# A change to a kernel

A Trainium2 kernel in Tile. Each change is traced through the code before it is run; then its result is given, and at the end why.

## The inputs

From the reference program:

~~~python
D_MODEL = 1024
BATCH = 1
SEQ = 1024
DEPTH = 1
DEC_BATCH = 1
DEC_SEQ = 32
PAST_LEN = 1024
CHUNK = 64
D_MIX = D_MODEL
D_CONV = D_MIX // 2
CONV_WIDTH = 31
CONV_BUF = CONV_WIDTH - 1
D_HGRN = D_MIX - D_CONV
HGRN_HEADS = 4
HGRN_DK = D_HGRN // HGRN_HEADS
HGRN_DV = D_HGRN // HGRN_HEADS
D_IN = 2 * D_CONV + 4 * D_HGRN
SPLITS = (D_CONV, 2 * D_CONV, 2 * D_CONV + D_HGRN, 2 * D_CONV + 2 * D_HGRN, 2 * D_CONV + 3 * D_HGRN)
N_MEM = 256
MEM_HEADS = 4
MEM_HEAD_DIM = D_MODEL // MEM_HEADS
D_FF = 2816
EPS = 1e-6
kernel_name = 'hymba_conformer_hgrn2_streaming_step'
_first_inputs = setup_inputs
~~~

The reference program's inputs, by name, type and shape:

~~~text
x_prompt: float32 [1, 1024, 1024]
x_sample: float32 [1, 32, 1024]
mem_prompt: float32 [1, 256, 1024]
state_conv: float32 [1, 1, 30, 512]
state_hgrn: float32 [1, 1, 4, 128, 128]
cache_mem_k: float32 [1, 1, 256, 4, 256]
cache_mem_v: float32 [1, 1, 256, 4, 256]
ffn1_norm: float32 [1, 1024]
ffn1_w_gate: float32 [1, 1024, 2816]
ffn1_w_up: float32 [1, 1024, 2816]
ffn1_w_down: float32 [1, 2816, 1024]
mix_norm: float32 [1, 1024]
w_in: float32 [1, 1024, 3072]
conv_dw: float32 [1, 31, 512]
conv_dw_b: float32 [1, 512]
conv_ln_g: float32 [1, 512]
conv_ln_b: float32 [1, 512]
hgrn_lb: float32 [2, 512]
hgrn_norm: float32 [1, 4, 128]
w_out: float32 [1, 1024, 1024]
mem_norm: float32 [1, 1024]
mem_wk: float32 [1, 1024, 1024]
mem_wv: float32 [1, 1024, 1024]
xattn_norm: float32 [1, 1024]
xattn_wq: float32 [1, 1024, 1024]
xattn_wo: float32 [1, 1024, 1024]
ffn2_norm: float32 [1, 1024]
ffn2_w_gate: float32 [1, 1024, 2816]
ffn2_w_up: float32 [1, 1024, 2816]
ffn2_w_down: float32 [1, 2816, 1024]
final_norm: float32 [1024]
~~~

## The kernel

This version passes the check below. Parts that the changes do not touch are left out, as marked.

~~~python
from contextlib import ExitStack
import concourse.bass as bass
import concourse.tile as tile
from concourse import mybir
from concourse.masks import make_identity
from concourse._compat import with_exitstack
F32 = mybir.dt.float32
F32R = mybir.dt.float32r
I32 = mybir.dt.int32
AF = mybir.ActivationFunctionType
ALU = mybir.AluOpType
AX = mybir.AxisListType
PSUM = bass.MemoryType.PSUM
DRAM = bass.MemoryType.DRAM
P = 128
D = 1024
KT = D // P
NP = 1024
NS = 32
T = NP + NS
DFF = 2816
NF = DFF // P
FC = 4
NH = 4
HD = 256
NM = 256
CW = 31
CB = CW - 1
DC = 512
NCT = DC // P
UX = CB + NP + CB + NS
YX = UX - CB
EPS = 1e-6
BLK = ((0, 384), (384, 384), (768, 288))
LOOK = 2
RATE_CONV = 0.85
RATE_HEAD = 0.9
LN_STEP = 4
RATE_LAST = 1.4
LAG = 2
ORDERED = {mybir.EngineType.DVE, mybir.EngineType.PE}
@with_exitstack
def trunk(ctx: ExitStack, tc: tile.TileContext, a: dict, o: list):
    nc = tc.nc
    act, dve, pool, pe = nc.scalar, nc.vector, nc.gpsimd, nc.tensor
    (y_p, y_s, ncv_p, nhg_p, nmk, nmv, ncv_s, nhg_s) = o
    const = ctx.enter_context(tc.tile_pool(name="const", bufs=1))
    apool = ctx.enter_context(tc.tile_pool(name="apool", bufs=1))
    wpool = ctx.enter_context(tc.tile_pool(name="wpool", bufs=3))
    ps = ctx.enter_context(tc.tile_pool(name="ps", bufs=8, space=PSUM))
    dram = ctx.enter_context(tc.tile_pool(name="dram", bufs=1, space=DRAM))
    def bank(name):
        return ps.tile([P, 512], F32, tag="ps", name=name)
    ident = const.tile([P, P], F32, name="ident")
    make_identity(nc, ident)
    ones = const.tile([P, P], F32, name="ones")
    dve.memset(ones, 1.0)
    eps_t = const.tile([P, 1], F32, name="eps_t")
    dve.memset(eps_t, EPS)
    A = apool.tile([P, 2, KT, T], F32R, tag="A", name="A")
    r_t = const.tile([P, T], F32, name="r_t")
    def f32(ap):
        return ap.bitcast(F32)
    rows = [("ffn1_norm", 8), ("mix_norm", 8), ("xattn_norm", 8), ("ffn2_norm", 8), ("final_norm", 8),
            ("mem_norm", 8), ("conv_dw_b", 4), ("conv_ln_g", 4), ("conv_ln_b", 4), ("hgrn_lb", 8), ("hgrn_norm", 4)]
    nrow = sum(n for _, n in rows)
    vecs = const.tile([P, nrow], F32, name="vecs")
    dwc = const.tile([P, CW * NCT], F32, name="dwc")
    col = {nm: sum(n for _, n in rows[:i]) for i, (nm, _) in enumerate(rows)}
    lb = const.tile([P, NH], F32, name="lb")
    oml = const.tile([P, NH], F32, name="oml")
    noml = const.tile([P, NH], F32, name="noml")
    def vec_rows(t, r0, part):
        for nm, n in part:
            src = a[nm]
            if len(src.shape) == 3:
                src = src.rearrange("a b c -> (a b c)")
            elif len(src.shape) == 2:
                src = src.rearrange("a b -> (a b)")
            nc.sync.dma_start(out=t[r0:r0 + n, :], in_=src.rearrange("(r p) -> r p", p=P))
            r0 += n
    def vec_cols(t, c0, n):
        pv = bank("pv")
        pe.transpose(pv[:, :n], t, ident[:n, :n])
        dve.tensor_copy(vecs[:, c0:c0 + n], pv[:, :n])
    def other_vectors(sp):
        n0 = rows[0][1]
        vrow = sp.tile([nrow - n0, P], F32, name="vrow")
        vec_rows(vrow, 0, rows[1:])
        drow = sp.tile([CW * NCT, P], F32, name="drow")
        nc.sync.dma_start(out=drow, in_=a["conv_dw"].rearrange("a k (c p) -> (a k c) p", p=P))
        yield
        vec_cols(vrow, n0, nrow - n0)
        pd = bank("pd")
        pe.transpose(pd[:, :CW * NCT], drow, ident[:CW * NCT, :CW * NCT])
        dve.tensor_copy(dwc, pd[:, :CW * NCT])
        yield
        l0 = vecs[:, col["hgrn_lb"]:col["hgrn_lb"] + 4]
        l1 = vecs[:, col["hgrn_lb"] + 4:col["hgrn_lb"] + 8]
        mx = sp.tile([P, 4], F32, name="mx")
        dd = sp.tile([P, 2, 4], F32, name="dd")
        dve.tensor_tensor(mx, l0, l1, ALU.max)
        dve.tensor_tensor(dd[:, 0, :], l0, mx, ALU.subtract)
        dve.tensor_tensor(dd[:, 1, :], l1, mx, ALU.subtract)
        act.activation(dd, dd, AF.Exp)
        dve.tensor_tensor(mx, dd[:, 0, :], dd[:, 1, :], ALU.add)
        dve.reciprocal(mx, mx)
        dve.tensor_tensor(lb, dd[:, 0, :], mx, ALU.mult)
        dve.tensor_scalar(noml, lb, 1.0, None, ALU.subtract)
        dve.tensor_scalar(oml, noml, -1.0, None, ALU.mult)
        yield
    def gcol(nm, i):
        c = col[nm] + i
        return vecs[:, c:c + 1]
    units = []
    def unit(src, d1):
        units.append((src, d1))
        return len(units) - 1
    wraw, wsplit = {}, {}
    state = {"dma": 0, "split": 0}
    def fetch():
        j = state["dma"]
        src, d1 = units[j]
        t = wpool.tile([P, 1024], F32, tag="wraw", name=f"wraw{j}")
        w = src.shape[1] * src.shape[2]
        nc.sync.dma_start(out=t[:, :w].rearrange("p (a b) -> p a b", a=d1), in_=src)
        wraw[j] = t
        state["dma"] += 1
    def advance(i):
        while state["dma"] < min(i + LOOK + 2, len(units)):
            fetch()
            if state["dma"] - state["split"] > 1:
                split()
        while state["split"] < min(i + LOOK + 1, len(units)):
            split()
    def split(into=None):
        j = state["split"]
        if j not in wraw:
            fetch()
        t = wraw.pop(j)
        d1 = units[j][1]
        if into is None:
            hi = wpool.tile([P, 1024], F32R, tag="whi", name=f"whi{j}")
            lo = wpool.tile([P, 1024], F32R, tag="wlo", name=f"wlo{j}")
        else:
            both = into.tile([P, 2, 1024], F32R, tag="A", name=f"w{j}")
            hi, lo = both[:, 0, :], both[:, 1, :]
        act.activation(hi, t, AF.Copy)
        dve.tensor_tensor(lo, t, f32(hi), ALU.subtract)
        wsplit[j] = (hi.rearrange("p (a b) -> p a b", a=d1), lo.rearrange("p (a b) -> p a b", a=d1))
        state["split"] += 1
    def mm3(outs, lh, ll, rh, rl, start, stop):
        n = len(outs)
        for b in range(n):
            pe.matmul(outs[b], lh, rh[b], start=start, stop=False)
            pe.matmul(outs[b], lh, rl[b], start=False, stop=False)
        for b in range(n):
            pe.matmul(outs[b], ll, rh[b], start=False, stop=stop)
    side = []
    def bg(gen, rate=1.0, start=False):
        job = [gen, rate, 0.0]
        if start:
            next(gen)
        side.append(job)
        return job
    def tick():
        for job in list(side):
            job[2] += job[1]
            while job[2] >= 1.0:
                job[2] -= 1.0
                try:
                    next(job[0])
                except StopIteration:
                    side.remove(job)
                    break
    def drain(job):
        if job in side:
            for _ in job[0]:
                pass
            side.remove(job)
    def chain(*gens):
        for g in gens:
            yield from g
    def chain_after(job, gen):
        while job in side:
            yield
        yield from gen
    def proj_steps(w, mcol, rhs, ks, name, by_block=False):
        hi, lo = w
        pt = [bank(f"{name}_{b}") for b in range(3)]
        outs = [pt[b][:, :BLK[b][1]] for b in range(3)]
        def steps():
            for bs in ((0,), (1,), (2,)) if by_block else ((0, 1, 2),):
                for i, (kw, kx) in enumerate(ks):
                    rr = [rhs(kx, b) for b in bs]
                    mm3([outs[b] for b in bs], hi[:, kw, mcol:mcol + P], lo[:, kw, mcol:mcol + P],
                        [x[0] for x in rr], [x[1] for x in rr], i == 0, i == len(ks) - 1)
                    yield
        return outs, steps()
    def finish(pj):
        for _ in pj[1]:
            tick()
        return pj[0]
    def proj(*args, **kw):
        return finish(proj_steps(*args, **kw))
    def w_of(i):
        advance(i)
        return wsplit.pop(i)
    def w_now(i):
        while state["split"] <= i:
            split()
        return wsplit.pop(i)
    def a_rhs(k, b):
        c0, n = BLK[b]
        return A[:, 0, k, c0:c0 + n], A[:, 1, k, c0:c0 + n]
    ALLK = [(k, k) for k in range(KT)]
    def cols(b):
        return slice(BLK[b][0], BLK[b][0] + BLK[b][1])
    def split_to(hi, lo, src, g=None):
        if g is None:
            act.activation(hi, src, AF.Copy)
            dve.tensor_tensor(lo, src, f32(hi), ALU.subtract)
        else:
            act.activation(hi, src, AF.Copy, scale=g)
            dve.scalar_tensor_tensor(lo, src, g, f32(hi), ALU.mult, ALU.subtract)
    def split_x(x, m, nm, sl=slice(0, T)):
        split_to(A[:, 0, m, sl], A[:, 1, m, sl], x[:, m, sl], gcol(nm, m))
    def sum_sq(npool, x, m, tag="sq"):
        if m == 0:
            act.activation(r_t, x[:, m, :], AF.Square)
        else:
            sq = npool.tile([P, T], F32, tag=tag, name="sq", bufs=1)
            act.activation(sq, x[:, m, :], AF.Square)
            dve.tensor_tensor(r_t, r_t, sq, ALU.add)
    def rsqrt(r, v, s):
        dve.tensor_scalar(r.bitcast(I32), v.bitcast(I32), -0.5, float(0x5F3759DF), ALU.mult, ALU.add)
        for _ in range(3):
            dve.tensor_tensor(s, r, r, ALU.mult)
            dve.scalar_tensor_tensor(s, s, -0.5, v, ALU.mult, ALU.mult)
            dve.scalar_tensor_tensor(r, s, 1.5, r, ALU.add, ALU.mult)
    def col_sums(src, width, pc, c0=0):
        offs = [o for o in range(0, width - P + 1, P)] + ([width - P] if width % P else [])
        for j, o in enumerate(offs):
            pe.matmul(pc[:, c0 + j:c0 + j + 1], src[:, o:o + P], ones[:, 0:1], start=True, stop=True)
        return offs
    def col_root(pc, m, n):
        cv = const.tile([P, 3, 9], F32, tag="cv", name="cv", bufs=1)
        dve.tensor_scalar(cv[:, 0, :m], pc[:, :m], 1.0 / n, EPS, ALU.mult, ALU.add)
        rsqrt(cv[:, 1, :m], cv[:, 0, :m], cv[:, 2, :m])
        return [cv[:, 1, j:j + 1] for j in range(m)]
    def diags(cs, c0, w):
        out, at_ = [], c0
        for c, o in cs:
            if o + P <= at_ or o >= c0 + w:
                continue
            skip, n = at_ - o, min(o + P, c0 + w) - at_
            dg = const.tile([P, P], F32, tag="dg", name="dg", bufs=3)
            dve.tensor_scalar(dg, ident, c, None, ALU.mult)
            out.append((dg[:, skip:skip + n], at_ - c0, n))
            at_ += n
        return out
    def rows_of(dgs, w):
        pr = bank("pr")
        for dg, o, n in dgs:
            pe.matmul(pr[:, o:o + n], ones, dg, start=True, stop=True)
        return pr[:, :w]
    def spread(cs, c0, w):
        return rows_of(diags(cs, c0, w), w)
    def norm_root():
        pc = bank("pc")
        offs = col_sums(r_t, T, pc)
        cs = list(zip(col_root(pc, len(offs), D), offs))
        yield
        yield
        for c0, w in BLK:
            act.activation(r_t[:, c0:c0 + w], spread(cs, c0, w), AF.Copy)
            yield
    def kp(w, c0, n):
        return w[0].rearrange("(k p) n -> p k n", p=P)[:, :, c0:c0 + n]
    chunks = [(0, NF % FC)] if NF % FC else []
    while chunks[-1][0] + chunks[-1][1] < NF:
        chunks.append((chunks[-1][0] + chunks[-1][1], FC))
    def ffn_units(pre):
        plan = []
        for c0, n in chunks:
            gu = [(unit(kp(a[pre + "_w_gate"], f * P, P), KT), unit(kp(a[pre + "_w_up"], f * P, P), KT))
                  for f in range(c0, c0 + n)]
            wd = a[pre + "_w_down"][0][c0 * P:(c0 + n) * P, :].rearrange("(k p) n -> p k n", p=P)
            w = 1024 // n
            dn = [unit(wd[:, :, j * w:(j + 1) * w], n) for j in range((D + w - 1) // w)]
            plan.append((c0, n, gu, dn, w // P))
        return plan
    plan1 = ffn_units("ffn1")
    u_mem = {}
    for nm in ("mem_wk", "mem_wv"):
        wv = a[nm][0].rearrange("(k p) n -> p k n", p=P)
        for c in range(2):
            u_mem[nm, c] = [unit(wv[:, 2 * q:2 * q + 2, c * 512:(c + 1) * 512], 2) for q in range(4)]
    u_conv = [(unit(kp(a["w_in"], DC + c * P, P), KT), unit(kp(a["w_in"], c * P, P), KT)) for c in range(NCT)]
    HO = {"q": 2 * DC, "f": 3 * DC, "i": 4 * DC, "g": 5 * DC}
    u_head = [{kd: unit(kp(a["w_in"], HO[kd] + h * P, P), KT) for kd in "fqig"} for h in range(NH)]
    u_out = [unit(kp(a["w_out"], m * P, P), KT) for m in range(KT)]
    u_q = {}
    u_wo = {}
    def q_units(h):
        u_q[h] = [unit(kp(a["xattn_wq"], h * HD + j * P, P), KT) for j in range(2)]
    def wo_units(h):
        wv = a["xattn_wo"][0][h * HD:(h + 1) * HD, :].rearrange("(k p) n -> p k n", p=P)
        u_wo[h] = [unit(wv[:, :, j * 512:(j + 1) * 512], 2) for j in range(2)]
    q_units(0)
    for h in range(NH):
        if h:
            wo_units(h - 1)
        if h + 1 < NH:
            q_units(h + 1)
    wo_units(NH - 1)
    plan2 = ffn_units("ffn2")
    def hidden(fp, h, j, pg, pu):
        for b in range(3):
            w = BLK[b][1]
            t1 = fp.tile([P, 384], F32, tag="t1", name="t1", bufs=2)
            t2 = fp.tile([P, 384], F32, tag="t2", name="t2", bufs=2)
            dve.tensor_tensor(t1[:, :w], pg[b], r_t[:, cols(b)], ALU.mult)
            act.activation(t1[:, :w], t1[:, :w], AF.Silu)
            dve.tensor_tensor(t2[:, :w], pu[b], r_t[:, cols(b)], ALU.mult)
            dve.tensor_tensor(t2[:, :w], t1[:, :w], t2[:, :w], ALU.mult)
            split_to(h[:, 0, j, cols(b)], h[:, 1, j, cols(b)], t2[:, :w])
    def ffn_up(plan, ci, fp, first=None, job=None, start=None):
        c0, n, gu, dn, mper = plan[ci]
        h = fp.tile([P, 2, FC, T], F32R, tag="h", name="h", bufs=1)
        for j in range(n):
            gi, ui = gu[j]
            if j == 0 and start is not None:
                pg, pu = start(gi, ui)
            else:
                pg = finish(first) if j == 0 and first is not None else proj(w_of(gi), 0, a_rhs, ALLK, "pg")
                pu = proj(w_of(ui), 0, a_rhs, ALLK, "pu")
            drain(job)
            hidden(fp, h, j, pg, pu)
        return h
    class Ahead:
        def __init__(self, u, name, m0):
            self.u, self.name, self.m0, self.pj, self.done = u, name, m0, None, 0
        def made(self, m):
            if m < self.m0:
                return
            if self.pj is None:
                self.pj = proj_steps(w_of(self.u), 0, a_rhs, ALLK, self.name)
            while self.done < m:
                next(self.pj[1])
                self.done += 1
    def ffn_down(plan, ci, h, x, last=None):
        c0, n, gu, dn, mper = plan[ci]
        def h_rhs(k, b):
            return h[:, 0, k, cols(b)], h[:, 1, k, cols(b)]
        for ji, di in enumerate(dn):
            w = w_of(di)
            for jm in range(mper):
                m = ji * mper + jm
                pd = proj(w, jm * P, h_rhs, [(k, k) for k in range(n)], "pdn")
                for b in range(3):
                    dve.scalar_tensor_tensor(x[:, m, cols(b)], pd[b], 0.5, x[:, m, cols(b)], ALU.mult, ALU.add)
                if last is not None:
                    last(m)
    xd = dram.tile([KT, P, T], F32, name="xd")
    xs1 = ExitStack()
    x1p = xs1.enter_context(tc.tile_pool(name="x1p", bufs=1, side="right", reuse_waits="tile"))
    x = x1p.tile([P, KT, T], F32, name="x")
    xp0 = a["x_prompt"][0]
    xsm = a["x_sample"][0]
    xf = ExitStack()
    fp = xf.enter_context(tc.tile_pool(name="ffn1", bufs=1, reuse_waits="tile"))
    with tc.tile_pool(name="xin", bufs=1, reuse_waits="tile") as xin:
        ss = xin.tile([P, 9], F32, name="ss")
        rv = xin.tile([P, 2, 9], F32, name="rv")
        dve.memset(ss, 1.0)
        junk = xin.tile([P, D], F32, name="junk")
        g1 = xin.tile([rows[0][1], P], F32, name="g1")
        stage = []
        def load_x(*tts):
            for tt in tts:
                n = P if tt < 8 else NS
                t = xin.tile([P, D], F32, tag="xst", name="xst", bufs=5)
                nc.sync.dma_start(out=t[:n, :], in_=xp0[tt * P:(tt + 1) * P, :] if tt < 8 else xsm)
                stage.append((t, n))
        def turn(tt):
            t, n = stage[tt]
            for hf in range(2):
                px = bank("px")
                for kk in range(4):
                    k = hf * 4 + kk
                    pe.transpose(px[:, kk * P:kk * P + n], t[:n, k * P:(k + 1) * P], ident[:n, :n])
                dst = x[:, hf * 4:hf * 4 + 4, tt * P:tt * P + n]
                src = px.rearrange("p (k t) -> p k t", k=4)[:, :, :n]
                if hf:
                    act.activation(dst, src, AF.Copy)
                else:
                    dve.tensor_copy(dst, src)
        def square(tt):
            t, n = stage[tt]
            act.activation(junk[:n, :], t[:n, :], AF.Square, accum_out=ss[:n, tt:tt + 1])
        def root(b):
            bs = slice(3 * b, 3 * b + 3)
            dve.tensor_scalar(ss[:, bs], ss[:, bs], 1.0 / D, EPS, ALU.mult, ALU.add)
            rsqrt(rv[:, 0, bs], ss[:, bs], rv[:, 1, bs])
        def root_rows(b):
            cs = [(rv[:, 0, 3 * b + j:3 * b + j + 1], BLK[b][0] + j * P) for j in range(3)]
            act.activation(r_t[:, cols(b)], spread(cs, *BLK[b]), AF.Copy)
        def rest_of_x():
            for b in (1, 2):
                for tt in range(3 * b, 3 * b + 3):
                    turn(tt)
                    yield
                for k in range(KT):
                    split_x(x, k, "ffn1_norm", cols(b))
                    if k % 2:
                        yield
                for tt in range(3 * b - 3, 3 * b):
                    square(tt)
                    yield
                if b == 2:
                    root_rows(0)
                root(b - 1)
                yield
            for tt in range(6, 9):
                square(tt)
            yield
            root_rows(1)
            root(2)
            yield
            root_rows(2)
        def first_tile(gi, ui):
            pg = proj_steps(w_now(gi), 0, a_rhs, ALLK, "pg", True)
            pu = proj_steps(w_now(ui), 0, a_rhs, ALLK, "pu", True)
            for b in range(3):
                for pj in (pg, pu):
                    for _ in range(KT):
                        next(pj[1])
                        tick()
            return pg[0], pu[0]
        load_x(0)
        vec_rows(g1, 0, rows[:1])
        load_x(1, 2)
        fetch()
        load_x(3, 4)
        fetch()
        vec_cols(g1, 0, rows[0][1])
        for tt in range(3):
            turn(tt)
        for k in range(KT):
            split_x(x, k, "ffn1_norm", cols(0))
            if k == 0:
                split()
        load_x(5, 6, 7, 8)
        h = ffn_up(plan1, 0, fp, job=bg(chain(rest_of_x(), other_vectors(xin))), start=first_tile)
    memp = xs1.enter_context(tc.tile_pool(name="memp", bufs=1, side="right", reuse_waits="tile"))
    mT = memp.tile([P, 2, KT, NM], F32R, name="mT")
    fp2 = xf.enter_context(tc.tile_pool(name="ffn1b", bufs=1, reuse_waits="tile"))
    def mem_prep():
        for mt in range(2):
            t = wpool.tile([P, D], F32, tag="wraw", name="mem")
            ms = memp.tile([P, 6], F32, tag="ms", name="ms", bufs=2)
            nc.sync.dma_start(out=t, in_=a["mem_prompt"][0, mt * P:(mt + 1) * P, :])
            yield
            for hf in range(2):
                act.activation(bank("pmq"), t[:, hf * 512:(hf + 1) * 512], AF.Square, accum_out=ms[:, hf:hf + 1])
            dve.tensor_tensor(ms[:, 2:3], ms[:, 0:1], ms[:, 1:2], ALU.add)
            dve.tensor_scalar(ms[:, 3:4], ms[:, 2:3], 1.0 / D, EPS, ALU.mult, ALU.add)
            rsqrt(ms[:, 4:5], ms[:, 3:4], ms[:, 5:6])
            dve.tensor_scalar(t, t, ms[:, 4:5], None, ALU.mult)
            yield
            for hf in range(2):
                pt = bank("pmt")
                for kk in range(4):
                    pe.transpose(pt[:, kk * P:(kk + 1) * P], t[:, (hf * 4 + kk) * P:(hf * 4 + kk + 1) * P], ident)
                for kk in range(4):
                    k = hf * 4 + kk
                    split_to(mT[:, 0, k, mt * P:(mt + 1) * P], mT[:, 1, k, mt * P:(mt + 1) * P],
                             pt[:, kk * P:(kk + 1) * P], gcol("mem_norm", k))
                yield
    def last1(m):
        sum_sq(fp2, x, m)
        nc.sync.dma_start(out=xd[m], in_=x[:, m, :])
    ffn_down(plan1, 0, h, x)
    for ci in range(1, len(plan1)):
        if ci == len(plan1) - 1:
            jm = bg(mem_prep(), 0.2)
        h = ffn_up(plan1, ci, fp)
        ffn_down(plan1, ci, h, x, last1 if ci == len(plan1) - 1 else None)
    drain(jm)
    xf.close()
    kvd = dram.tile([2, 2, P, D], F32, name="kvd")
    def normed():
        for _ in range(2):
            yield
        yield from norm_root()
        jn[1] = 0.34
        for m in range(KT):
            dve.tensor_tensor(x[:, m, :], x[:, m, :], r_t, ALU.mult)
            split_x(x, m, "mix_norm")
            yield
    with tc.tile_pool(name="kvst", bufs=1, reuse_waits="tile") as kp_:
        jn = bg(normed())
        for ni, (nm, dst) in enumerate((("mem_wk", nmk), ("mem_wv", nmv))):
            for c in range(2):
                pk = [bank(f"pkv{mt}") for mt in range(2)]
                for q, ui in enumerate(u_mem[nm, c]):
                    wh, wl = w_of(ui)
                    for kk in range(2):
                        k = 2 * q + kk
                        for mt in range(2):
                            lh, ll = (mT[:, i, k, mt * P:(mt + 1) * P] for i in range(2))
                            pe.matmul(pk[mt], lh, wh[:, kk, :], start=k == 0, stop=False)
                            pe.matmul(pk[mt], lh, wl[:, kk, :], start=False, stop=False)
                            pe.matmul(pk[mt], ll, wh[:, kk, :], start=False, stop=k == KT - 1)
                        tick()
                for mt in range(2):
                    kv = kp_.tile([P, 512], F32, tag="kv", name="kv", bufs=2)
                    act.activation(kv, pk[mt], AF.Copy)
                    nc.sync.dma_start(out=dst[0, 0].rearrange("m h d -> m (h d)")[mt * P:(mt + 1) * P, c * 512:(c + 1) * 512],
                                   in_=kv)
                    nc.sync.dma_start(out=kvd[ni, mt, :, c * 512:(c + 1) * 512], in_=kv)
        drain(jn)
    xs1.close()
    mixo = ExitStack()
    mo = mixo.enter_context(tc.tile_pool(name="mixo", bufs=1, reuse_waits="tile"))
    uy = mo.tile([P, NCT, UX], F32, name="uy")
    ycv = mo.tile([P, NCT, YX], F32, name="ycv")
    with tc.tile_pool(name="heads", bufs=1, reuse_waits="tile") as hp, tc.manual_schedule(engines=ORDERED):
        def tmp(tag, bufs, name=None, dt=F32):
            return hp.tile([P, 384], dt, tag=tag, name=name or tag, bufs=bufs)
        for ct in range(NCT):
            pool.memset(uy[:, ct, 0:CB], 0.0)
        scv = hp.tile([CB, DC], F32, tag="kv", name="scv", bufs=1)
        nc.sync.dma_start(out=scv, in_=a["state_conv"][0, 0])
        m01 = r_t[:, 0:384]
        pool.memset(m01, 1.0)
        pool.memset(m01.rearrange("p (c t) -> p c t", t=64)[:, :, 0:1], 0.0)
        mf = hp.tile([P, P], F32, tag="s0", name="mf", bufs=1)
        pool.memset(mf, 1.0)
        pool.affine_select(out=mf, in_=mf, pattern=[[1, P]], compare_op=ALU.is_ge, fill=0.0, base=0,
                           channel_multiplier=-1)
        pool.memset(mf[0:64, 64:128], 0.0)
        mi = r_t[:, 384:512].bitcast(I32)
        pool.tensor_copy(mi, mf)
        zS = r_t[:, 512:640]
        pool.memset(zS, 0.0)
        at = [hp.tile([P, 3, P], F32, name=f"at{i}") for i in range(3)]
        for t in at:
            pool.memset(t, 0.0)
        glu_done = [False] * NCT
        def taps():
            left = {ct: 0 for ct in range(NCT)}
            turn_ = 0
            while left:
                ready = [ct for ct in left if glu_done[ct]][:2]
                if not ready:
                    yield
                    continue
                turn_ += 1
                ct = ready[turn_ % len(ready)]
                k = left[ct]
                w = dwc[:, k * NCT + ct:k * NCT + ct + 1]
                src = uy[:, ct, k:k + YX]
                if k == 0:
                    dve.tensor_scalar(ycv[:, ct, :], src, w, gcol("conv_dw_b", ct), ALU.mult, ALU.add)
                else:
                    dve.scalar_tensor_tensor(ycv[:, ct, :], src, w, ycv[:, ct, :], ALU.mult, ALU.add)
                left[ct] += 1
                if left[ct] == CW:
                    del left[ct]
                yield
        def staged(plan):
            for t in range(max(plan) + 1):
                for f in plan.get(t, []):
                    f()
                yield
        def layer_norm():
            YB = YX // 3
            plan, cur = {}, {}
            def sums(b, sl):
                s1, s2 = tmp("l1", 2)[:, :YB], tmp("l2", 2)[:, :YB]
                cur[b] = (s1, s2)
                dve.tensor_tensor(s1, ycv[:, 0, sl], ycv[:, 1, sl], ALU.add)
                dve.tensor_tensor(s2, ycv[:, 2, sl], ycv[:, 3, sl], ALU.add)
                dve.tensor_tensor(s1, s1, s2, ALU.add)
            def mean(b):
                cur["pm"] = bank("plm")[:, :YB]
                pe.matmul(cur["pm"], ones, cur[b][0], start=True, stop=True)
            def centre(b, sl, cts):
                s1, s2 = cur[b]
                for ct in cts:
                    dve.scalar_tensor_tensor(ycv[:, ct, sl], cur["pm"], -1.0 / DC, ycv[:, ct, sl], ALU.mult, ALU.add)
                    act.activation(s2 if ct else s1, ycv[:, ct, sl], AF.Square)
            def squares(b):
                s1, s2 = cur[b]
                dve.tensor_tensor(s1, s1, s2, ALU.add)
            def var(b):
                if b == 0:
                    cur["pc"] = bank("pc")
                cur["offs"] = col_sums(cur[b][0], YB, cur["pc"], 3 * b)
            def root():
                cur["cs"] = col_root(cur["pc"], 9, DC)
            def diag(b):
                cur["dg", b] = diags(list(zip(cur["cs"][3 * b:3 * b + 3], cur["offs"])), 0, YB)
            def rows_(b):
                cur["pr", b] = rows_of(cur["dg", b], YB)
            def scale(b, sl):
                for ct in range(NCT):
                    dve.tensor_tensor(ycv[:, ct, sl], ycv[:, ct, sl], cur["pr", b], ALU.mult)
# ... lines 611 to 626 left out
        def swish():
            for ct in range(NCT):
                act.activation(ycv[:, ct, :], ycv[:, ct, :], AF.Silu, bias=gcol("conv_ln_b", ct),
                               scale=gcol("conv_ln_g", ct))
                yield
        def fill_a():
            for ct in range(NCT):
                split_to(A[:, 0, ct, 0:NP], A[:, 1, ct, 0:NP], ycv[:, ct, 0:NP])
                split_to(A[:, 0, ct, NP:T], A[:, 1, ct, NP:T], ycv[:, ct, YX - NS:YX])
                yield
            for h in range(NH - 1):
                split_to(A[:, 0, 4 + h, :], A[:, 1, 4 + h, :], uy[:, h, 0:T])
                yield
        def last_out():
            for b in range(3):
                split_to(A[:, 0, KT - 1, cols(b)], A[:, 1, KT - 1, cols(b)], uy[:, NH - 1, cols(b)])
                yield
# ... lines 644 to 663 left out
        def new_conv():
            for nm, c0, dst in (("p", CB + NP - CB, ncv_p), ("s", UX - CB, ncv_s)):
                pt = bank("pnc")
                for ct in range(NCT):
                    pe.transpose(pt[:CB, ct * P:(ct + 1) * P], uy[:, ct, c0:c0 + CB], ident)
                nb = hp.tile([CB, DC], F32, tag="kv", name="nb", bufs=1)
                act.activation(nb, pt[:CB, :], AF.Copy)
                nc.sync.dma_start(out=dst[0, 0], in_=nb)
                yield
        drain(bg(new_conv()))
        PAIRS = [[(j * P, min(P, w - j * P)) for j in range((w + P - 1) // P)] for _, w in BLK]
        ST = {}
        def evac_f(h, pt, st):
            W = [w for _, w in BLK]
# ... lines 678 to 681 left out
            el = [hp.tile([P, 6], F32, tag="el", name="el", bufs=6) for _ in W]
# ... lines 683 to 707 left out
        def evac(kd, pt, st):
            out = st[kd] = [tmp({"q": "q", "i": "v", "g": "sg"}[kd], 3)[:, :w] for _, w in BLK]
            if kd == "i":
                for b in range(3):
                    act.activation(out[b], pt[b], AF.Copy)
                return
            for b in range(3):
# ... lines 715 to 721 left out
        def stage_a(h):
# ... lines 723 to 736 left out
            for b in range(3):
                pairs = PAIRS[b]
                nfull = sum(1 for _, n in pairs if n == P)
                for nm, src in (("tv", st["i"][b]), ("tk", st["kd"][b])):
# ... lines 741 to 743 left out
                    t = hp.tile([P, 3, P], F32, tag=nm, name=nm, bufs=3)
                    act.activation(t[:, :nfull, :], pt[:, :nfull, :], AF.Copy)
                    if nfull < len(pairs):
                        act.activation(t[:NS, nfull, :], pt[:NS, nfull, :], AF.Copy)
                    st[nm].append(t)
                yield
        def stage_b(h):
            st = ST[h]
            s0 = hp.tile([P, P], F32, tag="s0", name="s0", bufs=1)
            nc.sync.dma_start(out=s0, in_=a["state_hgrn"][0, 0, h])
            todo = {}
            def later(t, f):
                todo.setdefault(t, []).append(f)
            def chain_step(b, j, o0, n, chs, cur):
# ... lines 758 to 765 left out
                for ci, (q0, qn) in enumerate(chs):
# ... lines 767 to 769 left out
                    W = hp.tile([P, P], F32, tag="W", name="W", bufs=3)
                    S = hp.tile([P, P], F32, tag="S", name="S", bufs=2 * LAG + 1)
                    if cur["W"] is None:
                        dve.tensor_tensor(W, cur["S"], pk[ci], ALU.add)
                    else:
                        dve.scalar_tensor_tensor(W, cur["W"], cur["el"], pk[ci], ALU.mult, ALU.add)
                    act.activation(S, W, AF.Copy, scale=el)
                    cur["S"], cur["W"], cur["el"] = S, W, el
                if n < P:
                    nc.sync.dma_start(out=nhg_s[0, 0, h], in_=cur["S"])
            def outs(b, j, o0, n, chs, cur):
                if j == 0:
                    cur["on", b] = hp.tile([P, 3, P], F32, tag="on", name="on", bufs=3)
                po, on, qd = bank("po")[:, :P], cur["on", b], st["q"][b]
                for ci, (q0, qn) in enumerate(chs):
                    pe.matmul(po[q0:q0 + qn, :], qd[:, o0 + q0:o0 + q0 + qn], cur["states", b, j][ci],
                              start=True, stop=False, skip_group_check=True)
                pe.matmul(po[:n, :], at[b][:n, j, :n], st["tv"][b][:n, j, :], start=False, stop=True,
                          skip_group_check=True)
                c = 3 * b + j
                act.activation(on[:n, j, :], po[:n, :], AF.Square, accum_out=cur["sq"][:n, 0, c:c + 1])
                act.activation(on[:n, j, :], po[:n, :], AF.Copy)
            def norm(cur):
                v_, r_, u_ = (cur["sq"][:, i, :] for i in range(3))
                dve.tensor_scalar(v_, v_, 1.0 / P, EPS, ALU.mult, ALU.add)
                rsqrt(r_, v_, u_)
            def scale(b, pairs, cur):
                on = cur["on", b]
                for j, (o0, n) in enumerate(pairs):
                    c = 3 * b + j
                    act.activation(on[:n, j, :], on[:n, j, :], AF.Copy, scale=cur["sq"][:n, 1, c:c + 1])
            def back(b, pairs, cur):
                py = cur["py", b] = bank("py")
                for j, (o0, n) in enumerate(pairs):
                    pe.transpose(py[:, o0:o0 + n], cur["on", b][:n, j, :], ident[:n, :n])
            def gate(b, cur):
                c0, w = BLK[b]
                dve.scalar_tensor_tensor(uy[:, h, c0:c0 + w], cur["py", b][:, :w], gcol("hgrn_norm", h), st["g"][b],
                                         ALU.mult, ALU.mult)
            cur = {"S": zS, "W": None, "sq": hp.tile([P, 3, 9], F32, tag="st", name="st", bufs=2)}
# ... lines 810 to 860 left out
    x2p = xs2.enter_context(tc.tile_pool(name="x2p", bufs=1, side="right", reuse_waits="tile"))
    x = x2p.tile([P, KT, T], F32, name="x2")
    for m in range(KT):
        nc.sync.dma_start(out=x[:, m, :], in_=xd[m])
    with tc.tile_pool(name="outp", bufs=1, reuse_waits="tile") as op:
# ... lines 866 to 878 left out
    with tc.tile_pool(name="attn", bufs=1, reuse_waits="tile") as ap:
        Q, KV, PR, OF = {}, {}, {}, {}
        def do_q(h):
            q = Q[h] = ap.tile([P, 2, 2, T], F32R, tag="q", name="q", bufs=1)
            for j in range(2):
                pt = pq0 if h == j == 0 else proj(w_of(u_q[h][j]), 0, a_rhs, ALLK, "pq")
                for b in range(3):
                    w = BLK[b][1]
                    t = ap.tile([P, 384], F32, tag="t", name="t", bufs=2)[:, :w]
                    dve.tensor_tensor(t, pt[b], r_t[:, cols(b)], ALU.mult)
                    split_to(q[:, 0, j, cols(b)], q[:, 1, j, cols(b)], t)
        def load_kv(h, nm):
            if nm == "p":
                ksrc, vsrc = (kvd[i, :, :, h * HD:(h + 1) * HD].rearrange("c p d -> p c d") for i in range(2))
            else:
                ksrc, vsrc = (a[n][0, 0, :, h, :].rearrange("(c p) d -> p c d", p=P)
                              for n in ("cache_mem_k", "cache_mem_v"))
            kr = ap.tile([P, 2, HD], F32, tag="kr", name="kr", bufs=1)
            vr = ap.tile([P, 2, HD], F32, tag=f"vr{nm}", name="vr", bufs=1)
            nc.sync.dma_start(out=kr, in_=ksrc)
            nc.sync.dma_start(out=vr, in_=vsrc)
            return kr, vr
        def prep_kv(h, nm, kr, vr):
            kT = ap.tile([P, 2, 2, NM], F32R, tag="kT", name="kT", bufs=1)
# ... lines 903 to 907 left out
            pk3 = pk.rearrange("p (d m) -> p d m", d=2)
            act.activation(kT[:, 0], pk3, AF.Copy)
            dve.tensor_tensor(kT[:, 1], pk3, f32(kT[:, 0]), ALU.subtract)
            if nm == "p":
                vT = ap.tile([P, 2, 2, HD], F32R, tag="vT", name="vT", bufs=1)
# ... lines 913 to 915 left out
        def scores(h):
# ... lines 917 to 922 left out
            pr = PR[h] = ap.tile([P, 9, NM], F32, tag="pr", name="pr", bufs=1)
            for tt in range(9):
# ... lines 925 to 935 left out
                mx = ap.tile([P, 2], F32, tag="mx", name="mx", bufs=4)
# ... lines 937 to 943 left out
        def mix_values(h):
            vT, vs, pr = KV[h]["p"][1], KV[h]["s"][1], PR[h]
            of = OF[h] = ap.tile([P, 2, 2, T], F32R, tag="q" if h == NH - 1 else "of", name="of", bufs=1)
            for b in range(3):
                c0, w = BLK[b]
                np_ = min(w, NP - c0)
                pT = ap.tile([P, 2, 2, 384], F32R, tag="pT", name="pT", bufs=1)
                for mt in range(2):
                    pt = bank("ppt")
                    for j in range(np_ // P):
                        pe.transpose(pt[:, j * P:(j + 1) * P], pr[:, c0 // P + j, mt * P:(mt + 1) * P], ident)
                    act.activation(pT[:, 0, mt, :np_], pt[:, :np_], AF.Copy)
                    dve.tensor_tensor(pT[:, 1, mt, :np_], pt[:, :np_], f32(pT[:, 0, mt, :np_]), ALU.subtract)
                if np_ < w:
                    psT = ap.tile([P, 384], F32, tag="t", name="psT", bufs=2)[:, :2 * P].rearrange("p (a b) -> p a b", b=P)
                    pt = bank("pps")
                    for mt in range(2):
                        pe.transpose(pt[:, mt * P:(mt + 1) * P], pr[:, 8, mt * P:(mt + 1) * P], ident)
                    act.activation(psT, pt.rearrange("p (a b) -> p a b", b=P)[:, 0:2, :], AF.Copy)
                yield
                for dt_ in range(2):
# ... lines 965 to 971 left out
                    if np_ < w:
                        for mt in range(2):
                            pe.matmul(po[:, np_:w], vs[:, mt, dt_ * P:(dt_ + 1) * P], psT[:, mt, P - NS:P],
                                      start=mt == 0, stop=mt == 1, skip_group_check=True)
                    act.activation(of[:, 0, dt_, cols(b)], po[:, :w], AF.Copy)
                    dve.tensor_tensor(of[:, 1, dt_, cols(b)], po[:, :w], f32(of[:, 0, dt_, cols(b)]), ALU.subtract)
                yield
        def do_wo(h, last=None):
            of = OF[h]
            def o_rhs(k, b):
                return of[:, 0, k, cols(b)], of[:, 1, k, cols(b)]
# ... lines 983 to 999 left out
        def last_wo(m):
            split_x(x, m, "ffn2_norm")
            sum_sq(ap, x, m, "pr")
            ahead.made(m)
# ... lines 1004 to 1007 left out
    with tc.tile_pool(name="ffn2", bufs=1, reuse_waits="tile") as fp:
        gb = fp.tile([P, D], F32, name="gb")
        for hf in range(2):
            pg = bank("pgb")
            for kk in range(4):
                dg = const.tile([P, P], F32, tag="dg", name="dg", bufs=3)
                dve.tensor_scalar(dg, ident, gcol("final_norm", hf * 4 + kk), None, ALU.mult)
                pe.matmul(pg[:, kk * P:(kk + 1) * P], ones, dg, start=True, stop=True)
            act.activation(gb[:, hf * 512:(hf + 1) * 512], pg, AF.Copy)
        for ci in range(len(plan2) - 1):
            h = ffn_up(plan2, ci, fp, *((ahead.pj, jr) if ci == 0 else ()))
# ... lines 1019 to 1026 left out
        for tt in range(9):
            t0 = tt * P if tt < 8 else T - P
            pxt = [bank("pxt") for _ in range(2)]
            xt = fp.tile([P, D], F32, tag="xt", name="xt", bufs=2)
            y = fp.tile([P, D], F32, tag="y", name="y", bufs=2)
            sc = fp.tile([P, 4], F32, tag="sc", name="sc", bufs=2)
            for k in range(KT):
                pe.transpose(pxt[k // 4][:, k % 4 * P:(k % 4 + 1) * P], x[:, k, t0:t0 + P], ident)
            for hf in range(2):
                act.activation(xt[:, hf * 512:(hf + 1) * 512], pxt[hf], AF.Copy)
            py = [bank("pyt") for _ in range(2)]
            for j in range(4):
# ... lines 1039 to 1047 left out
            act.activation(xt, y, AF.Square, accum_out=sc[:, 0:1])
            dve.tensor_scalar(sc[:, 1:2], sc[:, 0:1], 1.0 / D, EPS, ALU.mult, ALU.add)
            rsqrt(sc[:, 2:3], sc[:, 1:2], sc[:, 3:4])
            dve.scalar_tensor_tensor(y, y, sc[:, 2:3], gb, ALU.mult, ALU.mult)
# ... lines 1052 to 1056 left out
_INS = ['x_prompt', 'x_sample', 'mem_prompt', 'state_conv', 'state_hgrn', 'cache_mem_k', 'cache_mem_v',
# ... lines 1058 to 1061 left out
_OUTS = [(1, 1024, 1024), (1, 32, 1024), (1, 1, 30, 512), (1, 1, 4, 128, 128), (1, 1, 256, 4, 256),
         (1, 1, 256, 4, 256), (1, 1, 30, 512), (1, 1, 4, 128, 128)]
def kernel(**inputs):
    import numpy as _np
    import concourse.bacc as _bacc
    from concourse.bass_utils import run_bass_kernel_spmd as _run
    nc = _bacc.Bacc("TRN2", target_bir_lowering=False, num_devices=1)
    arrays, args, outs = {}, {}, []
    for name in _INS:
        v = _np.ascontiguousarray(inputs[name])
        arrays[f"in_{name}"] = v
        args[name] = nc.dram_tensor(f"in_{name}", v.shape, mybir.dt.from_np(v.dtype), kind="ExternalInput").ap()
    for i, shape in enumerate(_OUTS):
        outs.append(nc.dram_tensor(f"out_{i}", shape, F32, kind="ExternalOutput").ap())
    with tile.TileContext(nc) as tc:
        trunk(tc, args, outs)
    r = _run(nc, [arrays], core_ids=[0])
    return tuple(r.results[0][f"out_{i}"] for i in range(len(_OUTS)))
~~~

## The check

Each version is built for the chip and then run in the instruction-level simulator with its race detector on. The run must end, and the outputs must be finite and agree with the reference within bounds. A version can fail by a data race, a semaphore race, a deadlock, NaN or inf, wrong values, a read of memory that it has not written, or a refusal by the build. The simulator fills memory that was never written with NaN and refuses most reads of bytes that still belong to an earlier tile. Tile gives a tile its slot at its first write; tiles of one tag take their slots in the order in which the code first writes them, while other ready work may be reordered; a deadlock over slots is found when the kernel is built. The race detector takes semaphore waits and drains, with what follows from them, as order. Queue order serves between TensorE's matmuls and transposes, except in the row-tile case below; on another engine it does not order a compute instruction's write after an earlier compute instruction's read, whatever the distance. It also counts as data races, when nothing orders them, two engines on one PSUM bank and 32-partition quadrant, reads included; two matmuls from different row tiles of one tiling mode into one bank and quadrant; and two Pool instructions in which different Q7 cores both read or both write the same 16 partitions, the cores being counted from each operand's start partition. A wait on an engine's compute instruction covers its earlier compute instructions. Most reads of SBUF or PSUM bytes last written under another tensor's name are refused, padding included.

## Change 1, to the kernel above

~~~diff
--- before.py
+++ after.py
@@ -38,6 +38,7 @@
 LN_STEP = 4
 RATE_LAST = 1.4
 LAG = 2
+START = {mybir.EngineType.DVE, mybir.EngineType.PE, mybir.EngineType.Activation}
 ORDERED = {mybir.EngineType.DVE, mybir.EngineType.PE}
 @with_exitstack
 def trunk(ctx: ExitStack, tc: tile.TileContext, a: dict, o: list):
@@ -55,8 +56,7 @@
     make_identity(nc, ident)
     ones = const.tile([P, P], F32, name="ones")
     dve.memset(ones, 1.0)
-    eps_t = const.tile([P, 1], F32, name="eps_t")
-    dve.memset(eps_t, EPS)
+    act.activation(ones[:, 0:1], ones[:, 1:2], AF.Copy)
     A = apool.tile([P, 2, KT, T], F32R, tag="A", name="A")
     r_t = const.tile([P, T], F32, name="r_t")
     def f32(ap):
@@ -370,17 +370,17 @@
     xsm = a["x_sample"][0]
     xf = ExitStack()
     fp = xf.enter_context(tc.tile_pool(name="ffn1", bufs=1, reuse_waits="tile"))
-    with tc.tile_pool(name="xin", bufs=1, reuse_waits="tile") as xin:
+    with tc.tile_pool(name="xin", bufs=1, reuse_waits="tile") as xin, tc.manual_schedule(engines=START):
         ss = xin.tile([P, 9], F32, name="ss")
         rv = xin.tile([P, 2, 9], F32, name="rv")
         dve.memset(ss, 1.0)
-        junk = xin.tile([P, D], F32, name="junk")
+        junk = wpool.tile([P, D], F32, tag="wlo", name="junk")
         g1 = xin.tile([rows[0][1], P], F32, name="g1")
         stage = []
         def load_x(*tts):
             for tt in tts:
                 n = P if tt < 8 else NS
-                t = xin.tile([P, D], F32, tag="xst", name="xst", bufs=5)
+                t = xin.tile([P, D], F32, tag="xst", name="xst", bufs=6)
                 nc.sync.dma_start(out=t[:n, :], in_=xp0[tt * P:(tt + 1) * P, :] if tt < 8 else xsm)
                 stage.append((t, n))
         def turn(tt):
~~~

### Trace

1. Hunks in order.
 - `START = {DVE, PE, Activation}`: a new constant.
 - `eps_t` and its DVE memset go. `act.activation(ones[:, 0:1], ones[:, 1:2], AF.Copy)` arrives, touching `ones` in SBUF.
 - The `xin` block gains `tc.manual_schedule(engines=START)`.
 - `junk` moves from `xin` to `wpool`, tag `wlo`, 3 slots.
 - Tag `xst` goes from 5 to 6 slots.

2. Removed `eps_t`: does a printed line read it? Every printed root uses the constant `EPS` through `tensor_scalar` and `rsqrt`. Left-out lines cannot be judged, so nothing printed breaks.

3. New activation on `ones`. `dve.memset(ones, 1.0)` writes all columns first, so column 1 is written under its own name. ScalarE reads 1.0 and writes 1.0 into column 0. The operands are SBUF, fp32 and disjoint columns, which is legal. The memset and the later PE reads in `col_sums` and `rows_of` are on other engines, and Tile tracks those accesses and places the waits. The value stays 1.0.

4. Space. `xin` loses `junk` at 4096 bytes per partition and gains one `xst` slot at 1024*4 = 4096 bytes, net zero. `wlo` tiles are [P, 1024] of 4-byte F32R and `junk` is [P, 1024] F32, so the slot size stays 4096. `const` shrinks by one small tile. No growth.

5. Can the ordered queues now deadlock over `xst`? Traced order: tiles 0 to 4 loaded, turns 0, 1, 2 and the block-0 splits, then `load_x(5, 6, 7, 8)`. In `rest_of_x`, b=1: turns 3, 4, 5, splits, squares 0, 1, 2. With six slots, tile 5 takes the sixth at once, so `turn(5)` does not wait for `square(0)`, which is the last access of tile 0 and stands later in the fixed order. Tiles 6, 7, 8 need slots 0, 1, 2, released by squares 0 to 2. Those stand before b=2's turns 6, 7, 8. Squares 3 to 5 and 6 to 8 follow and no further `xst` tile comes. No cycle.

6. Sync queue behind those waiting loads: does a square need a later DMA? Raw units 0 and 1 are fetched before tile 5, and `g1` after tile 0. The DMAs of `other_vectors` come after `rest_of_x` by `chain`. Nothing that releases tile 0 waits on them.

7. `junk` in `wlo`. First writes in code order: `lo0` by `split()` at k == 0, `lo1` by `w_now(ui)` before any tick, then `junk` at `square(0)`, around tick 8. They take slots 0, 1, 2. First chunk: 22 % 4 = 2 columns, so the next splits come from `w_of(gi)` at j=1, unit 2. By then `drain(job)` has run at j=0, so `square(8)` is already traced. `advance(2)` fetches units 2 to 5 and splits 2, 3, 4: `lo2`, `lo3` and `lo4` follow the unit 0 and 1 matmuls and `junk`, all traced inside `first_tile`. Every release stands earlier in the order than its claimant, so no cycle arises here.

8. Could `junk` data be read, or race with a later `lo` tile? `junk` is only an activation output; the useful result is `accum_out` in `ss`. Each of `lo2`, `lo3` and `lo4` is written whole by DVE before PE reads it, and the slot reuse from ScalarE to DVE carries Tile's release wait. Repeated squares write `junk` on one engine, with dependencies tracked by Tile. This closes.

9. PSUM in fixed order: 8 banks. `first_tile` holds up to 3 for `pg` and 3 for `pu`, leaving 2. `turn` uses two `px` banks, each freed by its copy right after; `root_rows` uses one; `vec_cols` and `pd` use one each, one after another. The holders of the six are freed in `hidden`, after the drain, and no tick needs a third bank. An order that is serial in the trace therefore proceeds.

10. Are block inputs in A before their matmuls in PE order? Block 1 starts after 16 ticks; b=1 needs 3 turn ticks and 4 split ticks. Block 2 starts after 32; its splits end near tick 18. `dg`, three slots, is consumed per `spread` by `rows_of`, with three diagonals per block. `r_t` is complete before `hidden`, because of `drain(job)`.

11. Manual scheduling ends with the `with`, in the same form that `heads` uses with `ORDERED`. Adding ScalarE fixes issue order only; semaphores remain Tile's.

12. Weighing: no fault emerged. The riskiest access is `junk` taking the third `wlo` slot under a fixed order; `drain(job)` before unit 2's split closes it, and the sixth `xst` slot closes the other hazard. The forecast is a pass, with small doubt over unseen readers of `eps_t`.

Verdict before the run: it passes the check (chance of passing: 89 in 100).

### Result

The version passed the check.

## Why change 1 passed

A near version deadlocked:

~~~text
DeadlockException: Deadlock detected!
Tile xst_176 (needed by I-177, InstDMACopy from kernel.py::384) is waiting for a slot of tag 'xst' (without tag= or offset=, a tile's tag is its name) of pool 'xin' (bufs=5); all of that tag's slots are held by xst_102, xst_105, xst_107, xst_111, xst_113.
Tile wraw5_586 (needed by I-587, InstDMACopy from kernel.py::126) is waiting for a slot of tag 'wraw' of pool 'wpool' (bufs=3); all of that tag's slots are held by wraw2_572, wraw3_574, wraw4_580.
If the tiles on a line above must be live at the same time, raise bufs= for their tag or give some of them another tag.
  line 1076, in kernel: with tile.TileContext(nc) as tc:
~~~

From that version to this one:

~~~diff
--- before.py
+++ after.py
@@ -375,5 +375,5 @@
         rv = xin.tile([P, 2, 9], F32, name="rv")
         dve.memset(ss, 1.0)
-        junk = xin.tile([P, D], F32, name="junk")
+        junk = wpool.tile([P, D], F32, tag="wlo", name="junk")
         g1 = xin.tile([rows[0][1], P], F32, name="g1")
         stage = []
@@ -381,5 +381,5 @@
             for tt in tts:
                 n = P if tt < 8 else NS
-                t = xin.tile([P, D], F32, tag="xst", name="xst", bufs=5)
+                t = xin.tile([P, D], F32, tag="xst", name="xst", bufs=6)
                 nc.sync.dma_start(out=t[:n, :], in_=xp0[tt * P:(tt + 1) * P, :] if tt < 8 else xsm)
                 stage.append((t, n))
~~~

The change fixes the issue order of DVE, PE and ScalarE in the opening block, so any tile whose slot is released only by a later instruction in that order can block the build. The tightest place is `xst`. `load_x` writes tiles 0 to 4 and then tile 5. In `rest_of_x`, b=1 does `turn(3)`, `turn(4)`, `turn(5)` and the splits, and only then `square(0)`, the last reader of tile 0.

With `bufs=6` tile 5 takes a free slot, `turn(5)` proceeds, and `square(0)` to `square(2)` (ticks 8 to 10) release the slots for tiles 6, 7 and 8 before their turns (ticks 12 to 14).

The near version has `bufs=5`. Its message names a sixth tile, xst_176, waiting while five others hold every slot. Those are likely tiles 0 to 4: tile 5 waits for `square(0)`, which stands behind `turn(5)` on the ordered ScalarE queue, and `turn(5)` needs tile 5. The `wraw` line is likely a consequence.

In the earlier kernel `bufs=5` passed because this block had no `manual_schedule`, so `square(0)` could go ahead of `turn(5)`. The rule comes from the code and the message: under a fixed order, a slot's release must not stand, on its own ordered engine, behind an instruction that depends on the tile waiting for that slot.

On a chip. No chip run of this version is shown, and a pass in the simulator leaves that open.

The trace in hindsight. Step 5 decided it: it followed tile 5 to the sixth slot and found that `square(0)` stands after `turn(5)`, which is the cycle the near version hit. The recounts hold: `square(0)` at tick 8, the block-2 splits ending at tick 18, and `advance(2)` splitting units 2, 3 and 4. The pass settles the doubt in steps 2 and 12 over unseen readers of `eps_t`: none breaks the build. It also settles that the third `wlo` slot for `junk` and the six held banks of step 9 do not deadlock. Step 11 rested partly on how the builder treats ScalarE under a fixed order; the run bears it out.

To carry over. When a block's engines are put under a fixed issue order, check for each rotating tag that the last access of the tile to be replaced does not stand, in its engine's order, behind an instruction that depends on the new tile, or wait for one that does; otherwise give the tag enough slots to hold both, or change the order.
